# A change to a kernel

A Trainium2 kernel in raw Bass. Each change is traced through the code before it is run; then its result is given, and at the end why.

## The inputs

From the reference program:

~~~python
D_MODEL = 1024
BATCH = 1
SEQ = 512
DEPTH = 1
SB_HEADS = 8
SB_HEAD_DIM = 64
SB_WIDTH = SB_HEADS * SB_HEAD_DIM
SB_BLOCK = 128
GLA_HEADS = 4
GLA_DK = 64
GLA_DV = 128
GLA_KW = GLA_HEADS * GLA_DK
GLA_VW = GLA_HEADS * GLA_DV
GLA_RANK = 16
GLA_TAU = 16.0
GLA_CHUNK = 64
D_FF = 2816
CONV_WIDTH = 3
EPS = 1e-6
IN_SIZES = (SB_WIDTH, SB_WIDTH, SB_WIDTH,
            GLA_KW, GLA_KW, GLA_VW, GLA_VW,
            GLA_RANK,
            D_MODEL, D_MODEL)
IN_TOTAL = sum(IN_SIZES)
DEPTH_2 = 2
N_MIXERS = 2
N_A_LAYERS = (DEPTH_2 + 1) // 2
N_B_LAYERS = DEPTH_2 // 2
CHUNK = 128
GATE_WIDTH = D_MODEL
GATE_GROUPS = 8
GATE_GROUP_DIM = GATE_WIDTH // GATE_GROUPS
WINDOW_DILATIONS = ((128, 1), (512, 4), (2048, 16))
N_DIL_GROUPS = len(WINDOW_DILATIONS)
ATT_HEADS = 8
HEAD_DIM = 64
ATT_WIDTH = ATT_HEADS * HEAD_DIM
N_BUCKETS = 32
MAX_EXACT = N_BUCKETS // 2
REL_MAX_DISTANCE = max(w for w, _ in WINDOW_DILATIONS)
D_FF_2 = 4 * D_MODEL
NEG_INF = -1e30
def setup_inputs(seed=0):
    out = dict(first_inputs(seed))
    for name, value in second_inputs(seed + 1).items():
        if name != "x":
            out[name + "_2"] = value
    return out
def setup_inputs(seed=0):
    import zlib
    import numpy as np
    out = dict(_drawn_inputs(seed))
    spreads = {}
    factors = {'b_gate': 8.0,
     'b_alpha': 2.968,
     'gla_norm_g': 6.777,
     'norm_ffn_g': 3.176,
     'conv_b': 8.0,
     'a_ln_g_2': 2.889,
     'a_ln_b_2': 7.053}
    for name, (base, spread) in spreads.items():
        noise = np.random.default_rng([zlib.crc32(name.encode()), seed]).standard_normal(out[name].shape)
        drawn = base * np.exp(spread * noise) if base else spread * noise
        out[name] = __import__('jax').numpy.asarray(drawn.astype(out[name].dtype))
    for name, factor in factors.items():
        out[name] = (out[name] * factor).astype(out[name].dtype)
    return out
~~~

## The kernel

This version passes the check below. Parts that the changes do not touch are left out, as marked.

~~~python
import math
from contextlib import ExitStack
import numpy as np
import concourse.bass as bass
from concourse import mybir
F32 = mybir.dt.float32
F32R = mybir.dt.float32r
ALU = mybir.AluOpType
ACT = mybir.ActivationFunctionType
AX = mybir.AxisListType.X
P = 128
T = 512
D = 1024
KD = D // P
EPS = 1e-6
NT = T // P
FF = 2816
KF = FF // P
FF2 = 4096
SLOTS = 4
LOOK = SLOTS - 1
UT = 8
DH = 64
VG = 128
GCH = 64
TAU = 16.0
NEG = -1e30
OFF_Q, OFF_K, OFF_V = 0, 512, 1024
OFF_GQ, OFF_GK, OFF_GV, OFF_GR, OFF_GA = 1536, 1792, 2048, 2560, 3072
OFF_G0 = 3088
OFF_G1 = OFF_G0 + D
GLA_PLAN = [("q", 0), ("k", 0), ("va", 0), ("decay", 0), ("vb", 0), ("cumulate", 0), ("scale", 0), ("gate", 0), ("gate", 1),
            ("turn", 0), ("gate", 2), ("states", 0), ("q", 1), ("k", 1), ("decay", 1), ("cumulate", 1), ("outputs", 0), ("va", 1),
            ("scale", 1), ("vb", 1), ("norms", 0),
            ("gate", 3), ("turn", 1), ("gate", 4), ("states", 1), ("gate", 5), ("normed", 0), ("outputs", 1),
# ... lines 36 to 42 stand in the diff
STREAM = [("gla", N_GLA), ("sb", N_SB), ("branch", 8), ("wout", 8), ("ffin", 2 * KF), ("ffout", 3 * KD),
          ("cgv", 8), ("cgu", 8), ("cgout", 8),
          ("up00", 16), ("down00", 16), ("up01", 16), ("down01", 16),
          ("dil", 36), ("dilout", 4),
          ("up10", 16), ("down10", 16), ("up11", 16), ("down11", 16)]
U0 = {}
NU = 0
for _name, _n in STREAM:
    U0[_name] = NU
    NU += _n
A0 = {}
NA = 0
for _name, _n in [("ga", 1), ("gla", N_GLA), ("sb", N_SB), ("branch", 16), ("wout", 8), ("ffin", 2 * KF), ("ffout", 8),
                  ("cgu", 8), ("cgout", 8), ("up00", 16), ("down00", 8), ("up01", 16), ("down01", 8),
                  ("dil", 36), ("dilout", 12), ("up10", 16), ("down10", 8), ("up11", 16), ("down11", 8)]:
    A0[_name] = NA
    NA += _n
X_SPLITS = ["wout", "ffout", "cgout", "down01", "dilout"]
SQUARES = ["start", "wout", "ffout", "cgout", "down01", "dilout", "down11"]
NORMS = [n for n in SQUARES if n != "ffout"]
X0 = {n: KD * (i + 1) for i, n in enumerate(X_SPLITS)}
S0 = {n: KD * (i + (i > SQUARES.index("ffout"))) for i, n in enumerate(SQUARES)}
N0 = {n: i for i, n in enumerate(NORMS)}
R0 = {}
_n = 0
for _name, _c in [("ogla", 4), ("osb", 4), ("y", 8), ("ffin", KF), ("v", 4), ("ug", 8), ("up00", 16), ("up01", 16),
                  ("dilo", 4), ("up10", 16), ("up11", 16)]:
    R0[_name] = _n
    _n += _c
# ... lines 72 to 84 left out
START_HALVES = slice(0, UT * P // 2), slice(UT * P // 2, UT * P)
# ... lines 86 to 147 left out
HEAD_ROWS = slice(0, 64), slice(64, 128)
# ... lines 149 to 166 left out
def build(nc, wst, gaw, xT, prm, cst, wup, wsT, bs, rb, onehot, fdram, out):
    es = ExitStack()
    with es:
# ... lines 170 to 193 left out
        PS = es.enter_context(nc.psum_tensor("ps", [P, 8 * T], F32))
        def bank(b, n=1):
            return PS[:, b * T:(b + n) * T]
        with ExitStack() as m1:
# ... lines 198 to 201 left out
            with ExitStack() as m:
# ... lines 203 to 211 left out
                gatt = sb("gatt", [P, 2, T], F32, m)
                gt = sb("gt", [P, 8, T], F32, m)
                gqk = sb("gqk", [P, 4, T], F32R, m)
                gtok = sb("gtok", [P, 6, T], F32R, m)
                gatr = sb("gatr", [P, 4, T], F32R, m)
# ... lines 217 to 220 left out
            with ExitStack() as m:
                sqk = sb("sqk", [P, 4, T], F32R, m)
                svp = sb("svp", [P, 2, NT, P], F32R, m)
# ... lines 224 to 240 left out
        with ExitStack() as m:
# ... lines 242 to 245 left out
            vt = sb("vt", [P, NT, D], F32, m)
            vr = sb("vr", [P, 2, NT, D], F32R, m)
# ... lines 248 to 251 left out
            st6 = sb("st6", [P, NT, 2, 6], F32, m)
            mv = sb("mv", [P, NT, 4], F32, m)
# ... lines 254 to 257 left out
        with ExitStack() as m:
# ... lines 259 to 261 left out
            sA = sb("sA", [P, NT, 4, STATS], F32, m)
            sB = sb("sB", [P, NT, 4, STATS], F32, m)
            sP = sb("sP", [P, NT, 4, STATS], F32, m)
            cross = sb("cross", [P, 2, P], F32, m)
            factored = sb("factored", [P, 2, NT, 2 * DH], F32, m)
            own = sb("own", [P, 2, 2, P], F32, m)
            dqk = sb("dqk", [P, 3, 4, T], F32R, m)
            dvt = sb("dvt", [P, 3, NT, 4, DH], F32R, m)
# ... lines 270 to 272 left out
            cAB = sb("cAB", [P, 4, NT, 4, 2], F32, m)
            sb("behind_mlp", [P, 36 * T - 28 * T - 3 * NT * 4 * STATS - 6 * P - NT * 32], F32, m)
# ... lines 275 to 314 left out
        def half_cols(half):
            return slice(half * T // 2, (half + 1) * T // 2)
        def half_bank(half):
            return bank((A0["down11"] + KD - 1 + half) % 2)[:, 0:T // 2]
        def half_tiles(half):
            return range(half * NT // 2, (half + 1) * NT // 2)
# ... lines 321 to 373 left out
        s_dch = sem("vector_chain")
# ... lines 375 to 389 left out
        s_gpe = sem("gla_multiplied")
        s_gdv = sem("gla_vector_done")
        s_gac = sem("gla_scalar_done")
        s_gpo = sem("gla_masked")
        s_sqk = sem("sb_qk_split")
        s_spe = sem("sb_multiplied")
# ... lines 396 to 433 left out
        s_boh = sem("bias_one_hot_rounded")
        s_bmm = sem("bias_rows_multiplied")
        s_bdv = sem("bias_rows_copied")
        s_dqk = sem("dilated_qk_split")
        s_dtv = sem("dilated_v_transposed")
        s_dvs = sem("dilated_v_split")
        s_dlo = sem("dilated_logits_multiplied")
        s_dof = sem("dilated_outputs_complete")
        s_dsm = sem("dilated_own_sums_added")
        s_min = sem("dilated_maxima_compared")
        s_mex = sem("merge_factors_done")
        s_fac = sem("first_merge_factors_ready")
        s_pmr = sem("first_pairs_merged")
        s_dop = sem("dilated_projection_part")
        s_frw = sem("merge_factor_rows_spread")
        s_fml = sem("merge_factors_multiplied")
        s_dtr = sem("dilated_transposed")
        s_dpv = sem("dilated_values_multiplied")
        s_dad = sem("dilated_bias_added")
        s_dlg = sem("dilated_logits_done")
        s_dco = sem("dilated_sums_copied")
        s_dac = sem("dilated_exp_done")
        s_dhi = sem("dilated_probs_hi_done")
        s_dsp = sem("dilated_probs_split")
        s_perm = sem("dilated_rows_permuted")
        s_out = sem("out_stored")
        s_fin = sem("out_ready")
        s_half = sem("last_half_multiplied")
# ... lines 462 to 469 stand in the diff
            return pe.matmul(o, w[0], x[1], start=False, stop=done, **kw)
        def mm3_heads(pe, heads, first, done=()):
            for i, (a, b) in enumerate(((0, 0), (1, 0), (0, 1))):
# ... lines 473 to 479 stand in the diff
                if what == "ga":
                    sp.dma_start(gaf[:, :, :], gaw).then_inc(s_gld, 16)
                elif what == "x":
                    sp.dma_start(h[:, m, :], xT[m]).then_inc(s_h0[m], 16)
                else:
                    c = START_HALVES[what == "second"]
                    sp.dma_start(raw[:, m, c], wst[m][:, c]).then_inc(s_raw[m] if what == "second" else s_fld[m], 16)
            sp.wait_ge(s_split, 1)
            sp.dma_start(raw[:, 0, :], wst[2]).then_inc(s_raw[0], 16)
            sp.dma_start(con[:, :, :], cst[:, 0:2 * P].rearrange("p (a b) -> p a b", a=2)).then_inc(s_cst, 16)
            sp.dma_start(wu[:, :], wup).then_inc(s_pin, 16)
            sp.dma_start(smask[:, :], cst[:, 2 * P:2 * P + T]).then_inc(s_pin, 16)
            sp.wait_ge(s_split, 2)
            sp.dma_start(raw[:, 1, :], wst[3]).then_inc(s_raw[1], 16)
            for k in range(3):
                sp.dma_start(wux[2 * GA * k:2 * GA * (k + 1), :], wup[:, P:2 * P]).then_inc(s_wux, 16)
            with sp.Fori(0, (NU - 4) // 2, 1) as i:
                for j in range(2):
                    n = 4 + j
                    sp.wait_ge(s_split, at(n - 1, i, 2))
                    sp.dma_start(raw[:, n % 2, :], wst[2 * i + n]).then_inc(s_raw[n % 2], 16)
            for half in range(2):
                for m in range(0, KD, 2):
                    sp.wait_ge(s_fin, KD * half + m + 2)
                    sp.dma_start(out[m:m + 2, :, half_cols(half)].rearrange("k p t -> p k t"),
                                 h[:, m:m + 2, half_cols(half)]).then_inc(s_out, 16)
            sp.wait_ge(s_out, 16 * KD)
        @block.tensor
        def _(pe):
# ... lines 509 to 517 left out
            def dense(u, a, groups, xs, i=None, us=0, as_=0, tick=None, banks=(0, 1), free=False):
                flat = [(g, t) for g, ts in enumerate(groups) for t in ts]
                for n, (g, (j, t, k)) in enumerate(flat):
# ... lines 521 to 526 left out
                    ins = mm3(pe, bank(banks[(a + g) % len(banks)]), w_tile((u + j) % SLOTS, t), xs(k), first, end)
# ... lines 528 to 538 left out
            def two_units(u, a, xs, early, own=None):
                for ks in (range(early), range(early, UT)):
                    for j in range(2):
# ... lines 542 to 545 left out
                        for k in ks:
                            ins = mm3(pe, bank(own[j] if own else (a + j) % 2), w_tile((u + j) % SLOTS, k), xs(k), k == 0, k == UT - 1)
                        if ks[-1] == UT - 1:
                            ins.then_inc(s_unit, 1)
            def loop(name, turns, nu, groups, xs, made, count, before=None, done=0, early=0, own=None):
                u, a, g = U0[name], A0[name], len(groups)
                assert nu % SLOTS == 0 and g % 2 == 0 and done % g == 0
                if done:
# ... lines 554 to 568 left out
                with pe.Fori(max(1, done // g), turns, 1) as i:
# ... lines 570 to 572 left out
                return pe.matmul(o, onesr[:, :], lo_, start=False, stop=True)
            def norm(name):
                pe.wait_ge(s_ssp, N0[name])
                over_partitions(bank(7), ssr[:, 0, :], ssr[:, 1, :]).then_inc(s_nmm, 1)
            pe.wait_ge(s_wz, 1)
            for _ in range(WARM):
                pe.matmul(bank(7), sq[:, 0, 0:P], sq[:, 0, :], start=True, stop=True)
            for j, k in START_PRODUCTS:
                if j == "ga":
                    if k == 0:
                        pe.wait_ge(s_gas, 1)
                    pe.wait_ge(s_xhi, k + 1)
                    pe.matmul(bank(GA_BANK), ga_weights(k), xhi[:, k, :], start=k == 0, stop=False)
                    pe.wait_ge(s_x, k + 1)
                    ins = pe.matmul(bank(GA_BANK), ga_weights(k), xlo[:, k, :], start=False, stop=k == KD - 1)
                    if k == KD - 1:
                        ins.then_inc(s_gam, 1)
                else:
                    if k == 0:
                        pe.wait_ge(s_fsp, j + 1)
                    if k == KD // 2:
                        unit_ready(j)
                    ins = mm3(pe, bank(START_BANKS.get(j, A0["gla"])), w_tile(j, k), x_tile(k), k == 0, k == KD - 1)
                    if k == KD - 1:
                        ins.then_inc(s_unit, 1)
            def start_norm():
                pe.wait_ge(s_fss, 1)
                over_partitions(bank(7), ssr[:, 0, :], ssr[:, 1, :]).then_inc(s_nmm, 1)
            def decay(p):
# ... lines 602 to 608 stand in the diff
                    pe.wait_ge(s_free, A0["ga"] + 1)
                    pe.matmul(bank(7), wu[:, 0:P], ga[:, :], start=True, stop=True).then_inc(s_gdm, 1)
            def turn(p):
                pe.wait_ge(s_free, A0["gla"] + GLA_UNITS.index(("vb", p)) + 1)
                pe.wait_ge(s_gdc, 3 * p + 3)
                if p:
                    pe.wait_ge(s_gdv, 8)
                    pe.wait_ge(s_gac, 2)
                for n, src in enumerate((gt[:, 7, :], gf[:, 2, :], gf[:, 3, :])):
                    for t in range(NT):
                        ins = pe.transpose(bank(2 + n)[:, t * P:(t + 1) * P], src[:, t * P:(t + 1) * P], ident)
                    ins.then_inc(s_gpe, 1)
# ... lines 621 to 640 stand in the diff
                        pe.matmul(both, gtok[:, 2 + 2 * q, c], gatr[:, 2 * q:2 * q + 2, c], start=t % 2 == 0, stop=False,
                                  skip_group_check=True)
                        pe.matmul(both[:, 0, :], gtok[:, 3 + 2 * q, c], gatr[:, 2 * q, c], start=False, stop=True, skip_group_check=True)
                for n in range(1, 8) if q == 3 else ():
                    c = slice(n * GCH, (n + 1) * GCH)
                    half = slice((n % 2) * GCH, (n % 2 + 1) * GCH)
                    for x, r in enumerate(HEAD_ROWS):
                        pe.matmul(gla_out(x)[:, n // 2, :, half], gstr[r, 0, n, :], gqk[r, 0:2, c], start=False, stop=False,
                                  skip_group_check=True)
                    for x, r in enumerate(HEAD_ROWS):
                        ins = pe.matmul(gla_out(x)[:, n // 2, 0, half], gstr[r, 1, n, :], gqk[r, 0, c], start=False, stop=True,
                                        skip_group_check=True)
                        if n == 7:
                            ins.then_inc(s_gpe, 1)
            def norms(p):
                for x in range(2):
                    pe.wait_ge(s_gdv, 8 * p + 7 + x)
                    over_partitions(bank(5 + x), gatr[:, 2 * x, :], gatr[:, 2 * x + 1, :]).then_inc(s_gpe, 1)
            before = None
            for what, p in GLA_PLAN:
                if (what, p) in GLA_UNITS:
                    n = GLA_UNITS.index((what, p))
                    tick = None
                    if before == "outputs":
                        tick = lambda q: outputs(p_before, q)
                    elif (what, p) == NORMS_IN:
                        tick = lambda q: norms(0) if q == 1 else None
                    if n in START_BANKS and n > 1:
                        dense(U0["gla"] + n, A0["gla"] + n, full(1), x_tile, banks=(START_BANKS[n],) * 2, free=True,
                              tick=lambda q: start_norm() if q == 0 else None)
                    elif n in BEHIND_START:
                        if BEHIND_START[n]:
                            pe.wait_ge(s_free, BEHIND_START[n])
                        dense(U0["gla"] + n, A0["gla"] + n, full(1), x_tile, free=True,
                              tick=lambda q: decay(0) if n == 3 and q == 0 else None)
                    elif n > 1:
                        dense(U0["gla"] + n, A0["gla"] + n, full(1), x_tile, tick=tick)
                elif what == "decay":
                    if p:
                        decay(p)
                elif what == "turn":
                    turn(p)
                elif what == "states":
                    states(p)
                elif what == "norms" and p:
                    norms(p)
                before, p_before = what, p
            def branch(n, count=1):
                if n == 1:
                    pe.wait_ge(s_sbk, 8)
                for j in range(n - 1, n - 1 + count):
                    order = (2, 0, 1, 3) if j == 0 else range(4)
                    def tile(k):
                        if j == 0:
                            pe.wait_ge(s_r, R0["ogla"] + order.index(k) + 1)
                        return ogla_pair(k)
                    dense(U0["branch"] + j, A0["branch"] + 2 * j, [[(0, 4 * m + k, k) for k in order] for m in range(2)],
                          x_tile if j >= 4 else tile, banks=BRANCH_BANKS)
            for p in range(4):
                u, a = U0["sb"] + SB_PAIR * p, A0["sb"] + SB_PAIR * p
                def units(j, n=1):
                    dense(u + j, a + j, full(n), x_tile)
                def scores():
                    for j in (3, 2, 0, 1):
# ... lines 705 to 711 stand in the diff
                        pe.wait_ge(s_swl, 2 * p + 1)
                    for j in range(NT):
                        for c in range(j + 1):
                            o, i = CO[c] + P * (j - c), ZO[j] + P * c
                            ins = pe.transpose(turned_bank(p, x)[:, o:o + P], stick(x)[:, i:i + P], ident)
                    ins.then_inc(s_spe, 1)
                def products(p=p):
                    pe.wait_ge(s_swl, 2 * p + 2)
                    for x in range(2):
                        w_hi, w_lo = weights_pair(x)
                        for c in range(NT):
                            cols = slice(CO[c], CO[c] + T - P * c)
                            for part, w in enumerate((w_hi, w_lo)):
                                ins = pe.matmul(products_bank(p, x)[:, c * P:], svp[:, x, c, :], w[:, cols], start=c == 0 and part == 0,
                                                stop=part == 1, skip_group_check=True)
                    ins.then_inc(s_spe, 1)
                def values_turned():
                    pe.wait_ge(s_free, a + 3)
                    if p == 0:
                        pe.wait_ge(s_gac, 4)
                    for c in range(NT):
                        ins = pe.transpose(bank(5)[:, c * P:(c + 1) * P], svf[:, c * P:(c + 1) * P], ident)
                    ins.then_inc(s_spe, 1)
                if p == 0:
                    units(0, 3)
                dense(u + SB_R, a + SB_R, full(1), x_tile,
                      tick=lambda q: products_before() if q == 0 and p else values_turned() if q == 1 else None)
                products_before = products
# ... lines 740 to 769 left out
            def token_sums():
                pe.wait_ge(s_ss, S0["ffout"] + 2 * KD)
                for n, src in enumerate((ssum2, ssum)):
                    for t in range(NT):
                        ins = pe.matmul(bank(7)[:, NT * n + t:NT * n + t + 1], src[:, t * P:(t + 1) * P], ones[:, 0:1],
                                        start=n == 0 and t == 0, stop=True, skip_group_check=True)
                ins.then_inc(s_cts, 1)
            def spread():
                pe.wait_ge(s_ctk, 1)
                for n in range(2):
                    for t in range(NT):
                        ins = pe.matmul(bank(7 - n)[:, t * P:(t + 1) * P], rtk[:, NT * n + t:NT * n + t + 1].to_broadcast([P, P]), ident,
                                        start=t == 0, stop=True, skip_group_check=True)
                ins.then_inc(s_csp, 1)
            def positions_mixed(g):
# ... lines 785 to 790 left out
                c = slice(g * P, (g + 1) * P)
                for t in range(NT):
                    both = mixed_halves(g)[:, t, :, :]
                    pe.matmul(both, vr[:, 0, t, c], wsr[:, :, g, :], start=t % 2 == 0, stop=False, skip_group_check=True)
                    ins = pe.matmul(both[:, 0, :], vr[:, 1, t, c], wsr[:, 0, g, :], start=False, stop=True, skip_group_check=True)
                ins.then_inc(s_spa, 1)
            for f in range(2):
                for j in range(4):
                    u = U0["cgv"] + 4 * f + j
                    unit_ready(u)
                    for kk in range(2):
# ... lines 802 to 804 left out
                        for t in range(NT):
# ... lines 806 to 809 left out
                            c = slice(t * P, (t + 1) * P)
                            ins = mm3(pe, bank(CG_BANKS[f][t]), (xhi[:, k, c], xlo[:, k, c]),
# ... lines 812 to 847 left out
            def last_sums(half):
                tiles = half_tiles(half)
                for part, (made, count, src) in enumerate(((s_ss, S0["down11"] + KD - 1, ssum),
                                                           (s_sqd, S0["down11"] + KD + half, sq[:, (KD - 1) % 2, :]))):
                    pe.wait_ge(made, count)
                    for t in tiles:
                        ins = pe.matmul(bank(7)[:, t:t + 1], src[:, t * P:(t + 1) * P], ones[:, 0:1], start=part == 0 and t == tiles[0],
                                        stop=part == 1, skip_group_check=True)
                ins.then_inc(s_nmm, 1)
            def last_spread(half):
                tiles = half_tiles(half)
                pe.wait_ge(s_rb, N0["down11"] + 1 + half)
                for t in tiles:
                    ins = pe.matmul(bank(6)[:, t * P:(t + 1) * P], rtok[:, t:t + 1].to_broadcast([P, P]), ident, start=t == tiles[0],
                                    stop=True, skip_group_check=True)
                ins.then_inc(s_rbb, 1)
            def last_down(groups, xs):
# ... lines 865 to 869 left out
                for half in range(2):
                    if half:
                        pe.wait_ge(s_free, a + KD - 1)
                    for k in range(2 * UT):
# ... lines 874 to 876 left out
                        ins = mm3(pe, half_bank(half), w_tile(n % SLOTS, k % UT), [x[:, half_cols(half)] for x in xs(k)],
# ... lines 878 to 886 left out
            def logits(n):
# ... lines 888 to 892 left out
                rows = [slice(0, 64), slice(64, 128)]
                if part:
                    c = slice(T - (t + 1) * P, T - t * P)
                    k0 = (t - 1) * P if t else 0
                    blocks = [(2, c, slice(k0, (t + 1) * P), slice(0 if t else P, 2 * P))]
                else:
                    blocks = [(o, slice((3 - t) * P, (4 - t) * P), slice(t * P, (t + 1) * P), slice(o * P, (o + 1) * P)) for o in range(2)]
                for i, (o, q, k, c) in enumerate(blocks):
                    for a, b in ((0, 2), (1, 2), (0, 3)):
                        for x, r in enumerate(rows):
                            ins = pe.matmul(logit_half(n)[:, x, c], dqk[r, o, a, q], dqk[r, o, b, k],
                                            start=n % 2 == 0 and i == 0 and (a, b) == (0, 2), stop=b == 3, skip_group_check=True)
                ins.then_inc(s_dlo, 1)
            def turned(n):
# ... lines 907 to 909 left out
                for x in range(2):
                    for j in range(first_col(n) // P, 2):
                        c = slice(j * P, (j + 1) * P)
                        ins = pe.transpose(step_bank(n)[:, x, c], dp[:, n % 2, x, c], ident)
                ins.then_inc(s_dtr, 1)
            def sums(n):
# ... lines 916 to 923 left out
                for x in range(2):
                    for j in range(first_col(n) // P, 2):
                        o, kt = (2, t - 1 + j) if part else (j, t)
                        c = slice(x * 256 + j * P, x * 256 + (j + 1) * P)
                        both = bank(6)[:, x * 256:(x + 1) * 256].rearrange("p (h c) -> p h c", h=2)
                        ins = pe.matmul(both, dvt[:, o, kt, 2 * x:2 * x + 2, :].rearrange("p b d -> p (b d)"), dpt[:, n % 2, :, c],
                                        start=x == 0 and j == first_col(n) // P, stop=j == 1, skip_group_check=True)
                ins.then_inc(s_dpv, 1)
            def v_turned(v):
# ... lines 933 to 937 left out
                for t in range(NT):
# ... lines 939 to 941 left out
            def out_part(m):
# ... lines 943 to 952 left out
                for k in range(3):
# ... lines 954 to 956 left out
                    ins = mm3(pe, part_bank(m), w_tile(u % SLOTS, f), out_pair(k), k == 0, k == 2 and m < 4)
# ... lines 958 to 961 left out
            def factor_rows(p, part):
# ... lines 963 to 969 left out
                for t in range(NT):
# ... lines 971 to 999 left out
            for m in LAST_PARTS:
                if m < 4:
                    acc_wait(A0["dilout"] + 4 + m)
                ins = mm3(pe, part_bank(m), w_tile(u % SLOTS, m), out_pair(3), m < 4, True)
                ins.then_inc(s_dop if m != LAST_PARTS[-1] else s_unit, 1)
            def first_up_units():
                u, a = U0["up10"], A0["up10"]
                def tile(j, k):
                    ins = mm3(pe, up_bank(j), w_tile((u + j) % SLOTS, k), x_tile(k), k == 0, k == KD - 1)
# ... lines 1009 to 1030 left out
        def _(act):
# ... lines 1032 to 1080 left out
                    act.wait_ge(s_raw[m] if what == "second" else s_fld[m], 16)
                    act.activation(whi[:, m, c], raw[:, m, c], ACT.Copy).then_inc(s_hi if what == "second" else s_fhi, 1)
                if (what, m) in SQUARE_BEHIND:
                    first_square(SQUARE_BEHIND[what, m])
            hi(2 - LOOK)
            first_square(6)
            first_square(7)
            act.wait_ge(s_gam, 1)
            hi(0)
            rms("start")
            before = None
            for what, p in GLA_PLAN:
                if (what, p) in GLA_UNITS:
                    if GLA_UNITS.index((what, p)):
                        hi(U0["gla"] + GLA_UNITS.index((what, p)))
                elif what == "decay":
                    ba = par[:, C_BA + p:C_BA + p + 1]
                    act.wait_ge(s_gdm, p + 1)
                    if p:
                        act.wait_ge(s_gdc, 3 * p)
                    chain(act.activation(gt[:, 1, :], bank(7), ACT.Abs, bias=ba))
                    chain(act.activation(gt[:, 1, :], gt[:, 1, :], ACT.Exp, scale=-1.0))
                    act.activation(gt[:, 1, :], gt[:, 1, :], ACT.Ln, bias=1.0).then_inc(s_gad, 1)
                elif (what, p) == ("turn", 0):
                    act.wait_ge(s_wux, 48)
                    act.wait_ge(s_free, A0["ga"] + 1)
                    act.activation(wur[:, :], wux[:, :], ACT.Copy)
                    act.activation(gar[0:2 * GA, :], ga[:, :], ACT.Copy)
                    act.activation(gar[4 * GA:6 * GA, :], ga[:, :], ACT.Copy).then_inc(s_gah, 1)
# ... lines 1110 to 1116 stand in the diff
                elif what == "norms":
                    for x in range(2):
                        act.wait_ge(s_gpe, 11 * p + 10 + x)
                        if p:
                            act.wait_ge(s_gdn, x + 1)
                        act.activation(grm[:, x, :], bank(5 + x), ACT.Sqrt, bias=eps[:, 0:1], scale=1.0 / VG).then_inc(s_gac, 1)
                if before == "outputs":
                    for x in range(2):
                        act.wait_ge(s_gpe, 11 * p_before + 8 + x)
                        act.activation(o_gla[:, 2 * p_before + x, :].rearrange("p (t c) -> p t c", c=P), gla_out(x)[:, :, 0, :],
                                       ACT.Copy).then_inc(s_goc, 1)
                before, p_before = what, p
            for j in range(3):
                hi(U0["sb"] + j)
            def outputs_swapped(p):
                act.wait_ge(s_spe, 6 * p + 6)
                if p:
                    act.wait_ge(s_sob, p)
                act.activation(swapped[0:DH, :], products_bank(p, 0)[DH:P, :], ACT.Copy)
                act.activation(swapped[DH:P, :], products_bank(p, 1)[0:DH, :], ACT.Copy).then_inc(s_swp, 1)
            def weights_hi(p, x):
                act.wait_ge(s_spe, 6 * p + 4 + x)
                act.activation(weights_pair(x)[0], turned_bank(p, x)[:, 0:CW], ACT.Copy).then_inc(s_swh, 1)
            for p in range(4):
                u = U0["sb"] + SB_PAIR * p
                E = 6 * p
                def sigmoids(x):
                    act.wait_ge(s_spe, E + 2 + x)
# ... lines 1145 to 1202 left out
            for n, e in enumerate((eps2, eps)):
                act.activation(rtk[:, NT * n:NT * n + NT], bank(7)[:, NT * n:NT * n + NT], ACT.Sqrt, bias=e[:, 0:1], scale=1.0 / D).then_inc(s_ctr, 1)
# ... lines 1205 to 1207 left out
            for f in range(2):
# ... lines 1209 to 1212 left out
                for t in range(NT):
# ... lines 1214 to 1299 left out
            def attend(tick):
                if tick in OUT_HI_AT:
                    hi(U0["dilout"] + OUT_HI_AT[tick])
                if tick in SUMS_AT:
# ... lines 1304 to 1307 left out
                    for x, r in enumerate(HEAD_ROWS):
                        act.activation(own[r, n % 2, :, :], sum_parts(x)[r, :, :], ACT.Copy)
                        ins = act.activation(cross[r, n % 2, :], sum_parts(x)[HEAD_ROWS[1 - x], 0, :], ACT.Copy)
# ... lines 1311 to 1348 left out
        def _(dve):
# ... lines 1350 to 1362 left out
            def sums_split(name):
                dve.wait_ge(s_ss, S0[name] + KD)
                split(ssr[:, 0, :], ssr[:, 1, :], ssum[:, :], s_ssp)
# ... lines 1366 to 1369 left out
            def split(hi_, lo_, src, sem_=None):
                chain(dve.tensor_copy(hi_, src))
                ins = dve.tensor_tensor(lo_, src, hi_.bitcast(F32), ALU.subtract)
                if sem_ is None:
                    chain(ins)
                else:
                    ins.then_inc(sem_, 1)
# ... lines 1377 to 1419 left out
            lo(2 - LOOK)
            dve.wait_ge(s_cst, 16)
            chain(dve.tensor_copy(onesr[:, :], ones))
            for n in range(5, KD):
                first_sum(n)
            dve.wait_ge(s_ss, KD)
            dve.wait_ge(s_gam, 1)
            split(ssr[:, 0, :], ssr[:, 1, :], ssum[:, :], s_fss)
            lo(0)
            inverse_rms("start")
            dve.wait_ge(s_gam, 1)
            dve.tensor_tensor(ga[:, :], bank(GA_BANK)[0:2 * GA, :], rbc[0:2 * GA, :], ALU.mult).then_inc(s_free, 1)
            def normed(f):
                dve.wait_ge(s_gac, f + 1)
                o = o_gla[:, f, :]
                chain(dve.reciprocal(grm[:, f % 2, :], grm[:, f % 2, :]))
                dve.scalar_tensor_tensor(o, o, par[:, C_GG + f:C_GG + f + 1], grm[:, f % 2, :], ALU.mult, ALU.mult).then_inc(s_gdn, 1)
            def outputs(p):
                for x in range(2):
                    dve.wait_ge(s_goc, 2 * p + x + 1)
                    o = o_gla[:, 2 * p + x, :]
                    o4 = o.rearrange("p (t c) -> p t c", c=P)
                    chain(dve.tensor_tensor(o4, gla_out(x)[:, :, 1, :], o4, ALU.add))
                    chain(dve.tensor_tensor(gatt[:, x, :], o, o, ALU.mult))
                    split(gatr[:, 2 * x, :], gatr[:, 2 * x + 1, :], gatt[:, x, :], s_gdv)
            before = None
            for what, p in DVE_GLA_PLAN:
                E = 11 * p
# ... lines 1448 to 1454 stand in the diff
                        if n:
                            lo(U0["gla"] + n)
                        rows(U0["gla"] + n, A0["gla"] + n, dst, b=START_BANKS.get(n))
                elif what == "cumulate":
                    if p == 0:
                        dve.wait_ge(s_pin, 32)
                    ba = par[:, C_BA + p:C_BA + p + 1]
                    dve.wait_ge(s_gad, 2 * p + 1)
                    chain(dve.tensor_scalar(gt[:, 0, :], bank(7), ba, 0.0, ALU.add, ALU.min))
                    chain(dve.tensor_tensor(gt[:, 0, :], gt[:, 0, :], gt[:, 1, :], ALU.subtract))
                    cum = gt[:, 2, :]
                    dve.tensor_tensor_scan(cum, smask[:, :], gt[:, 0, :], 0.0, ALU.mult, ALU.add).then_inc(s_gdc, 1)
                    dve.wait_ge(s_gdc, 3 * p + 1)
                    c3 = cum.rearrange("p (n c) -> p n c", c=GCH)
                    lastc = c3[:, :, GCH - 1:GCH].to_broadcast([P, 8, GCH])
                    dve.tensor_tensor(gt[:, 3, :].rearrange("p (n c) -> p n c", c=GCH), lastc, c3, ALU.subtract).then_inc(s_gdc, 1)
                elif what == "scale":
                    dve.wait_ge(s_gad, 2 * p + 2)
                    dve.wait_ge(s_free, A0["gla"] + GLA_UNITS.index(("k", p)) + 1)
                    chain(dve.scalar_tensor_tensor(gt[:, 0, :], gf[:, 0, :], DH ** -0.5, gt[:, 4, :], ALU.mult, ALU.mult))
                    split(gqk[:, 0, :], gqk[:, 1, :], gt[:, 0, :])
                    chain(dve.tensor_tensor(gt[:, 1, :], gf[:, 1, :], gt[:, 5, :], ALU.mult))
                    split(gqk[:, 2, :], gqk[:, 3, :], gt[:, 1, :])
                    dve.tensor_tensor(gt[:, 7, :], gf[:, 1, :], gt[:, 6, :], ALU.mult).then_inc(s_gdc, 1)
                elif what == "turn":
                    for n in range(3):
                        dve.wait_ge(s_gpe, E + 1 + n)
                        split(gtok[:, 2 * n, :], gtok[:, 2 * n + 1, :], bank(2 + n), s_gdv)
                    for x in range(2):
                        dve.wait_ge(s_gpe, E + 4 + x)
                        dve.tensor_copy(gatt[:, x, :], bank(5 + x)).then_inc(s_gat, 1)
                elif what == "states":
                    if p == 0:
                        dve.wait_ge(s_gah, 1)
                        dve.tensor_tensor(gar[2 * GA:4 * GA, :], ga[:, :], gar[0:2 * GA, :].bitcast(F32), ALU.subtract).then_inc(s_gal, 1)
# ... lines 1490 to 1495 stand in the diff
                            ds = sbank(x, n - 1)[r, :]
                            if n == 1:
                                chain(dve.tensor_copy(gst[r, 1, :], ds))
                            else:
# ... lines 1500 to 1508 stand in the diff
                    outputs(p_before)
                before, p_before = what, p
            def qk(u, a, p, which=(0, 1), ahead=True):
                for j in which:
                    if ahead:
                        lo(u + j)
                    dve.wait_ge(s_unit, u + j + 1)
                    if p:
                        dve.wait_ge(s_spe, 6 * p - 3)
                    dst = sq[:, j, :]
                    dve.scalar_tensor_tensor(dst, bank((a + j) % 2), DH ** -0.5 if j == 0 else 1.0, rbc[:, :], ALU.mult,
                                             ALU.mult).then_inc(s_free, 1)
                    dve.wait_ge(s_free, a + j + 1)
                    split(sqk[:, 2 * j, :], sqk[:, 2 * j + 1, :], dst, s_sqk)
            qk(U0["sb"], A0["sb"], 0)
            lo(U0["sb"] + 2)
            rows(U0["sb"] + 2, A0["sb"] + 2, svf[:, :])
            def output(p):
                dve.wait_ge(s_swp, p + 1)
                o = o_sb[:, p, :] if p < 3 else swapped[:, :]
                dve.tensor_tensor(o[0:DH, :], products_bank(p, 0)[0:DH, :], swapped[0:DH, :], ALU.add)
                ins = dve.tensor_tensor(o[DH:P, :], products_bank(p, 1)[DH:P, :], swapped[DH:P, :], ALU.add)
                if p < 3:
                    ins.then_inc(s_sob, 1)
                else:
                    chain(ins)
            def weights_lo(p, x):
                w_hi, w_lo = weights_pair(x)
                dve.wait_ge(s_swh, 2 * p + x + 1)
                dve.tensor_tensor(w_lo, turned_bank(p, x)[:, 0:CW], w_hi.bitcast(F32), ALU.subtract).then_inc(s_swl, 1)
            for p in range(4):
                u, a = U0["sb"] + SB_PAIR * p, A0["sb"] + SB_PAIR * p
                E = 6 * p
                def values_split():
                    dve.wait_ge(s_spe, E + 1)
                    vv = bank(5).rearrange("p (c d) -> p c d", d=P)
                    for x in range(2):
                        d, other = HEAD_ROWS[x], HEAD_ROWS[1 - x]
# ... lines 1547 to 1571 left out
                if p == 3:
                    split(*ogla_pair(2), o_gla[:, 2, :], s_r)
                    dve.wait_ge(s_spe, E + 3)
                    for k in range(2):
                        split(*ogla_pair(k), o_gla[:, k, :], s_r)
                lo(u + SB_G)
                if p == 3:
                    gate_rows()
                    split(*ogla_pair(3), o_gla[:, 3, :], s_r)
# ... lines 1581 to 1598 left out
            for j in range(KD):
# ... lines 1600 to 1604 left out
                if j == 2:
                    dve.wait_ge(s_sob, 3)
                    for k in range(3):
                        split(xhi[:, k, :], xlo[:, k, :], o_sb[:, k, :], s_r)
# ... lines 1609 to 1614 left out
                if j >= 4:
                    lo(u)
                    for m in range(2):
                        f = 2 * j + m - KD
                        dve.wait_ge(s_yad, f + 1)
                        split(yr[:, 0, f, :], yr[:, 1, f, :], yf[:, m, :], s_r)
                if j == 2:
                    output(3)
                    split(xhi[:, 3, :], xlo[:, 3, :], swapped[:, :], s_r)
# ... lines 1624 to 1630 left out
            def hidden_tile(m, i=None):
# ... lines 1632 to 1648 left out
                split(hid[:, 0, k, :], hid[:, 1, k, :], gl[:, m, :], s_r)
# ... lines 1650 to 1665 left out
            split(wsr[:, 0, :, :], wsr[:, 1, :, :], wsf[:, :, :], s_wsr)
            def statistics(f, t):
                dve.wait_ge(s_cac, NT * f + t + 1)
# ... lines 1669 to 1679 left out
            for t in range(NT):
                statistics(1, t)
            for t in range(NT):
# ... lines 1683 to 1702 left out
            def gated(g):
# ... lines 1704 to 1709 left out
                row = bsb[:, g:g + 1, :].to_broadcast([P, NT, P])
# ... lines 1711 to 1742 left out
            def mlp(layer, g):
                for half in range(2):
# ... lines 1745 to 1749 left out
                    def up_split(m, i=None):
                        dve.wait_ge(s_ms, at(k0 + m + 1, i, 4))
                        k = m if i is None else i * 4 + m
                        split(mh[:, 0, k, :], mh[:, 1, k, :], ms[:, m % 2, :], s_r)
# ... lines 1754 to 1758 left out
                    if layer == 0:
                        for m in range(first):
                            up_unit(m, bank(THIRD_BANK if m == 2 else (A0[up] + m) % 2))
                            if m == 5 and half == 0:
# ... lines 1763 to 1767 left out
                                split(b_hi, b_lo, groups, s_bhi)
# ... lines 1769 to 1808 left out
            def out_of_bank(k):
# ... lines 1810 to 1826 left out
                split(dqk[:, o, 2 * j, :], dqk[:, o, 2 * j + 1, :], dst, s_dqk)
# ... lines 1828 to 1834 left out
            def weights(p):
# ... lines 1836 to 1845 left out
                for part, c in enumerate((c2, c1)):
                    c, r = (v.unsqueeze(3).to_broadcast([P, NT, 2, DH]) for v in (c, c3))
# ... lines 1848 to 1866 left out
            def outputs_split(j):
# ... lines 1868 to 1872 left out
                split(*out_pair(j), oM[:, ::-1], s_r)
# ... lines 1874 to 1891 left out
            def attend(tick):
# ... lines 1893 to 1900 left out
                if tick in V_SPLIT_AT:
# ... lines 1902 to 1905 left out
                    split(dvt[:, v % 3, :, 0::3, :], dvt[:, v % 3, :, 1:3, :], bank(7).rearrange("p (t x d) -> p t x d", x=2, d=DH), s_dvs)
# ... lines 1907 to 1964 left out
        def _(pool):
# ... lines 1966 to 1979 left out
            for p in range(2):
                for x in range(2):
                    pool.wait_ge(s_gat, 2 * p + x + 1)
                    a3 = gatt[:, x, :].rearrange("p (t c) -> p t c", c=P)
                    chain(pool.affine_select(out=a3, in_=a3, pattern=[[0, NT], [1, P]], compare_op=ALU.is_ge, fill=0.0,
                                             base=0, channel_multiplier=-1))
                    pool.memset(a3[0:GCH, :, GCH:P], 0.0).then_inc(s_gpo, 1)
            pool.wait_ge(s_gdn, 2)
            chain(pool.memset(restart[:, :], 0.0))
            for j in range(NT):
# ... lines 1990 to 1993 left out
            for p in range(4):
                for x in range(2):
                    pool.wait_ge(s_sbk, 2 * p + x + 1)
                    for j in range(NT):
                        d = stick_and_keep(x, slice(ZO[j] + P * j, ZO[j] + P * j + P))
# ... lines 1999 to 2021 left out
            for n in range(STEPS):
# ... lines 2023 to 2028 left out
                if n % 8 == 3:
                    pool.wait_ge(s_dac, n + 1)
                    for t in range(NT):
# ... lines 2032 to 2066 left out
def stream(a):
    w = a["w_in"][0]
    first = {"q": lambda p: OFF_GQ + P * p, "k": lambda p: OFF_GK + P * p, "va": lambda p: OFF_GV + 2 * P * p,
             "vb": lambda p: OFF_GV + 2 * P * p + P, "gate": lambda f: OFF_G0 + P * f}
# ... lines 2071 to 2129 left out
~~~

## The check

Each version is built for the chip and then run in the instruction-level simulator with its race detector on. The run must end, and the outputs must be finite and agree with the reference within bounds. A version can fail by a data race, a semaphore race, a deadlock, NaN or inf, wrong values, a read of memory that it has not written, or a refusal by the build. The simulator fills memory that was never written with NaN and refuses most reads of bytes that still belong to an earlier tile.

## Change 1, to the kernel above

~~~diff
--- before.py
+++ after.py
@@ -36,7 +36,7 @@
             ("gate", 6), ("normed", 1), ("gate", 7), ("norms", 1)]
 DVE_GLA_PLAN = GLA_PLAN[:4] + [("cumulate", 0), ("vb", 0)] + GLA_PLAN[6:]
 NORMS_IN = ("gate", 3)
-ROWS_FIRST = ("vb", 0)
+ROWS_FIRST = ("vb", 0), ("vb", 1)
 GLA_UNITS = [e for e in GLA_PLAN if e[0] in ("q", "k", "va", "vb", "gate")]
 N_GLA, N_SB = len(GLA_UNITS), 24
 SB_R, SB_G, SB_Q, SB_V, SB_PAIR = 3, 4, 6, 8, 6
@@ -462,8 +462,10 @@
         block = es.enter_context(nc.Block())
         def gla_out(x):
             return bank((5, 2)[x], 2).rearrange("p (t h c) -> p t h c", h=2, c=P)
+        def state_pair(n):
+            return bank((2, 3, 4, 7)[2 * (n % 2) + n // 4])[:, (n // 2 % 2) * 2 * P:(n // 2 % 2 + 1) * 2 * P].rearrange("p (x d) -> p x d", x=2)
         def sbank(x, n):
-            return bank((2, 3, 4, 7)[2 * x + n % 2])[:, (n // 2) * P:(n // 2 + 1) * P]
+            return state_pair(n)[:, x, :]
         def mm3(pe, o, w, x, first, done, **kw):
             pe.matmul(o, w[0], x[0], start=first, stop=False, **kw)
             pe.matmul(o, w[1], x[0], start=False, stop=False, **kw)
@@ -473,7 +475,7 @@
                 for x, (o, w, v) in enumerate(heads):
                     ins = pe.matmul(o, w[a], v[b], start=first and i == 0, stop=i == 2, skip_group_check=True)
                     if i == 2 and done:
-                        ins.then_inc(done[0], 1)
+                        ins.then_inc(*done)
         @block.sync
         def _(sp):
             for what, m in START_ORDER:
@@ -602,7 +604,7 @@
                 if p == 0:
                     pe.wait_ge(s_pin, 32)
                 if p:
-                    pe.wait_ge(s_gdv, 4)
+                    pe.wait_ge(s_gdv, 6)
                     pe.wait_ge(s_gal, 2)
                     pe.matmul(bank(7), wur[:, :], gar[:, :], start=True, stop=True).then_inc(s_gdm, 1)
                 else:
@@ -621,20 +623,19 @@
                 for t in range(NT):
                     c = slice(t * P, (t + 1) * P)
                     mm3_heads(pe, [(bank(5 + x)[:, c], (gqk[r, 2, c], gqk[r, 3, c]), (gqk[r, 0, c], gqk[r, 1, c]))
-                                   for x, r in enumerate(HEAD_ROWS)], t == 0, (s_gpe,) if t == NT - 1 else ())
+                                   for x, r in enumerate(HEAD_ROWS)], t == 0, (s_gpe, 1) if t == NT - 1 else ())
             def states(p):
                 pe.wait_ge(s_gdv, 8 * p + 3)
-                for x in range(2):
-                    for n in range(7):
-                        r = slice(64 * (n % 2), 64 * (n % 2) + 64)
-                        c = slice((n // 2) * P, (n // 2 + 1) * P)
-                        ins = mm3(pe, sbank(x, n),
-                                  (gtok[r, 0, c], gtok[r, 1, c]), (gtok[r, 2 + 2 * x, c], gtok[r, 3 + 2 * x, c]),
-                                  n < 2, True, skip_group_check=True)
-                    ins.then_inc(s_gpe, 1)
+                def chunk(n):
+                    r = slice(64 * (n % 2), 64 * (n % 2) + 64)
+                    c = slice((n // 2) * P, (n // 2 + 1) * P)
+                    return state_pair(n), (gtok[r, 0, c], gtok[r, 1, c]), (gtok[r, 2:6:2, c], gtok[r, 3:6:2, c])
+                for n in range(0, 6, 2):
+                    mm3_heads(pe, [chunk(n), chunk(n + 1)], n != 2)
+                mm3_heads(pe, [chunk(6)], False, (s_gpe, 2))
             def outputs(p, q):
                 if q < 2:
-                    pe.wait_ge(s_gdv, 8 * p + 5 + q)
+                    pe.wait_ge(s_gdv, 8 * p + (6 if q else 4))
                     for t in range(NT):
                         c = slice(t * P, (t + 1) * P)
                         both = gla_out(q)[:, t, :, :]
@@ -705,7 +706,7 @@
                         q, k = slice(j * P, (j + 1) * P), slice(0, (j + 1) * P)
                         mm3_heads(pe, [(bank(2 + 3 * x, 3)[:, ZO[j]:ZO[j] + P * (j + 1)],
                                         (sqk[r, 0, q], sqk[r, 1, q]), (sqk[r, 2, k], sqk[r, 3, k])) for x, r in enumerate(HEAD_ROWS)],
-                                  j != 0, (s_spe,) if j == 1 else ())
+                                  j != 0, (s_spe, 1) if j == 1 else ())
                 def weights_turned(x):
                     pe.wait_ge(s_swt, 2 * p + x + 1)
                     if x and p == 3:
@@ -1110,7 +1111,7 @@
                 elif what == "cumulate":
                     act.wait_ge(s_gdc, 3 * p + 2)
                     if p:
-                        act.wait_ge(s_gdv, 4)
+                        act.wait_ge(s_gdv, 6)
                     act.activation(gt[:, 4, :], gt[:, 2, :], ACT.Exp, scale=1 / TAU)
                     act.activation(gt[:, 5, :], gt[:, 2, :], ACT.Exp, scale=-1 / TAU)
                     act.activation(gt[:, 6, :], gt[:, 3, :], ACT.Exp, scale=1 / TAU).then_inc(s_gad, 1)
@@ -1448,7 +1449,7 @@
                 if (what, p) in GLA_UNITS:
                     n = GLA_UNITS.index((what, p))
                     dst = gate(p) if what == "gate" else gf[:, ("q", "k", "va", "vb").index(what), :]
-                    if (what, p) == ROWS_FIRST:
+                    if (what, p) in ROWS_FIRST:
                         rows(U0["gla"] + n, A0["gla"] + n, dst, b=START_BANKS.get(n))
                         lo(U0["gla"] + n)
                     else:
@@ -1490,6 +1491,9 @@
                         dve.tensor_tensor(wur[4 * GA:6 * GA, :], wux[4 * GA:6 * GA, :], wur[4 * GA:6 * GA, :].bitcast(F32),
                                           ALU.subtract).then_inc(s_gal, 1)
                     for x in range(2):
+                        dve.wait_ge(s_gpo, 2 * p + x + 1)
+                        split(gatr[:, 2 * x, :], gatr[:, 2 * x + 1, :], gatt[:, x, :], s_gdv)
+                    for x in range(2):
                         r = slice(64 * x, 64 * x + 64)
                         dve.wait_ge(s_gpe, E + 6 + x)
                         for n in range(1, 8):
@@ -1500,9 +1504,6 @@
                                 chain(dve.scalar_tensor_tensor(gst[r, n, :], gst[r, n - 1, :], gt[r, 4, n * GCH - 1:n * GCH], ds,
                                                                ALU.mult, ALU.add))
                     split(gstr[:, 0, 1:8, :], gstr[:, 1, 1:8, :], gst[:, 1:8, :], s_gdv)
-                    for x in range(2):
-                        dve.wait_ge(s_gpo, 2 * p + x + 1)
-                        split(gatr[:, 2 * x, :], gatr[:, 2 * x + 1, :], gatt[:, x, :], s_gdv)
                 elif what == "normed":
                     normed(p)
                 if before == "outputs":
~~~

### Trace

1. The diff in order.
- `ROWS_FIRST` becomes two entries and the vector test becomes `in`: order of `rows` and `lo` at ("vb", 1).
- `state_pair(n)` is new and `sbank(x, n)` reads through it: banks 2, 3, 4, 7.
- `mm3_heads` uses `ins.then_inc(*done)`; its callers pass `(s_gpe, 1)`, `(s_spe, 1)` and `(s_gpe, 2)`.
- `decay(1)` on PE waits `s_gdv` 6, was 4.
- `states(p)` on PE: four `mm3_heads` calls with 256-column outputs, one increment of 2.
- `outputs` on PE: waits `8p+4` (q=0) and `8p+6` (q=1), were 5 and 6.
- ACT `cumulate` with p=1 waits `s_gdv` 6, was 4.
- DVE `states`: the `gatr` splits move ahead of the recurrence and the `gstr` split.

2. Addresses of `state_pair`. The index is `2*(n%2)+n//4`. n=0 gives bank 2 columns 0:256, n=2 bank 2 columns 256:512, n=4 bank 3 0:256, n=6 bank 3 256:512. n=1 gives bank 4 0:256, n=3 bank 4 256:512, n=5 bank 7 0:256. No two overlap, and each fits one 2 KiB bank. DVE reads `sbank(x, n-1)` for n=1..7, so chunks 0..6, all of them written.

3. Operands. `gtok[r, 2:6:2, c]` picks planes 2 and 4, the hi halves of both value tiles; `gtok[r, 3:6:2, c]` picks 3 and 5, the lo halves. The old code used `2+2x` and `3+2x`, the same planes. The moving shape is [64, 2, 128], the output [128, 2, 128], and the weights `gtok[r, 0, c]` and `gtok[r, 1, c]` are [64, 128]. N=256 is within 512. Both planes lie in one tensor on the same partitions, and the step stays in a free dimension. `mm3_heads` forms (0,0), (1,0), (0,1), the same three products.

4. Start flags against written bits. First call, n=0: `first` is True, so banks 2 and 4 each get one start at i=0. Second call, n=2: `n != 2` is False; chunks 2 and 3 go to the other columns of banks 2 and 4. The Trainium skill's PSUM page says a start clears the whole bank's bits for the quadrants written and that a clear bit means overwrite, so these begin correctly. Third call, n=4: starts on banks 3 and 7. Last, chunk 6: False, bank 3 columns 256:512, bits clear. Does a start land on a bank with a group still open? The starts on 3 and 7 precede any other state write there, and those on 2 and 4 come first of all. Sums are right.

5. Row tiles. Even chunks use partitions 0:64 and odd chunks 64:128, interleaved. The same page forbids different row tiles from writing one bank at once. Even chunks touch only banks 2 and 3, odd ones only 4 and 7. Separate throughout.

6. Old contents of those banks. `turn` transposes into 2, 3, 4, and DVE splits them for `s_gdv` 8p+1..8p+3; `states` waits `8 * p + 3`. Bank 7 holds the decay product, read by ACT (Abs) and by DVE (`tensor_scalar` in cumulate). `turn` waits `s_gdc` 3p+3, the last increment of scale, which follows both readers through `s_gad`. Bank 7 is free.

7. `s_gpe` counts. For p=0: transposes 1..3, scores 4 and 5 (two heads, one each), states 5 to 7, outputs 8 and 9, norms 10 and 11. The last call has one head, so `i == 2` fires once with 2. DVE waits `E + 6 + x`, that is 6 and 7; both pass only after chunk 6. Base E=11 still holds for p=1: 12..16, then 18. Is 2 on a matmul legal? The overview says compute semaphores increment by 1, while DMA takes 16; whether an amount of 2 on an engine instruction is refused, no printed line shows. `then_inc` carries the amount explicitly. PE completes matmuls in order, so the earlier chunks have landed too. A residual doubt remains.

8. `s_gdv` counts. p=0: turn 1..3, `gatr` 4 and 5, `gstr` 6, outputs 7 and 8. p=1: 9..11, 12, 13, 14, 15, 16. `norms` waits `8 * p + 7 + x`, and `turn(1)` waits 8: both unchanged and right.

9. PE `outputs`, q=0, waits 4: it reads `gatr[:, 0:2, c]`, written by the first split. It writes banks 5 and 6. Is bank 6 still being read by DVE's copy to `gatt[:, 1, :]`? That copy stands in DVE `turn`, ahead of the split that yields 4, and the PSUM page states VectorE's queue is strict FIFO; `output(p)` likewise puts only its second instruction on `s_sob`. The following DVE chained waits also stand between. Meanwhile DVE may still read banks 2, 3, 4, 7 for states, disjoint from 5 and 6. Closed.

10. q=1 waits 6: `gatr` 2 and 3 are ready at 5, and `gla_out(1)` is banks 2 and 3, which still hold states until the recurrence ends. 6 is the `gstr` split, after every `sbank` read. q=3 reads `gstr` behind that same wait. A wait of 5 would have raced; 6 is what stands.

11. `decay(1)` rewrites bank 7. Chunk 5 there is read at n=6 of the recurrence, before count 6. Its wait is 6. ACT `cumulate` for p=1 overwrites `gt[:, 4, :]`, whose columns the recurrence reads as scalars; it also waits 6. Both former 4s meant `gstr`, and both moved. No cycle arises: DVE reaches 6 without needing decay(1), since states(0) precedes ("q", 1) in its plan.

12. Earlier `gatr` write, p=1. The prior readers are `norms(0)` matmuls (`s_gpe` 10, 11), run inside gate 3. DVE passed `s_gpe` 12..16 in `turn` 1 first, so they are over. The split reads `gatt` after `s_gpo` 2p+x+1, from Pool's last memset. `gatt` for p=1 comes from the copies in the same turn.

13. Can the moved `s_gpo` wait hang? Of other engines, Pool for (p, x) waits only for `s_gat` 2p+x+1, incremented in DVE `turn`, which precedes. Between p=0 and p=1 Pool has no other such wait. Lines 1966 to 1979 are left out, but the p=0 wait was needed before by the same DVE queue. PE `states` needs only 8p+3, so it does not wait on the splits either.

14. ("vb", 1): `rows` before `lo`. The prologue runs `lo(2 - LOOK)` then `lo(0)`, so `lo(n)` handles unit n+3. `rows` waits for unit n, whose split came with `lo(n-3)`. PE before that unit needs `s_gdv` 6 for outputs(0), already issued by DVE, and bank releases of older units, also issued. The deferred split serves unit n+3 and its raw slot, not needed by unit n. The bodies of `rows` and `lo` are left out; the ordering holds on the printed calls. `gf[:, 3, :]` was last read by turn(0), behind `s_gpe` 3, which DVE passed.

15. Other callers of `mm3_heads`: scores with `(s_gpe, 1)` or `()`, stick logits with `(s_spe, 1)` or `()`; the states calls without a tuple use the default `()`. An empty tuple is false, so nothing unpacks wrongly.

16. Weighing. All counts, banks and start flags agree. The riskiest new access is PE's write of banks 2 and 3 in outputs q=1 against DVE's state reads, closed by `8 * p + (6 if q else 4)`. The remaining doubts are the increment of 2 and the unseen bodies. The forecast is a pass.

Verdict before the run: it passes the check (chance of passing: 87 in 100).

### Result

The version passed the check. It also gave the right result on a Trainium2 chip.

## Why change 1 passed

A near version failed with a data race:

~~~text
PsumBankConflict: PSUM bank conflict (core 0): PE WRITE(ps) and the earlier DVE READ(ps) both use PSUM bank 2, partitions 0-31, and nothing orders them: the earlier instruction is DVE instruction #128 and engine PE is only synchronized with DVE instructions through #125.
[cut]
~~~

From that version to this one:

~~~diff
--- before.py
+++ after.py
@@ -636,5 +636,5 @@
             def outputs(p, q):
                 if q < 2:
-                    pe.wait_ge(s_gdv, 8 * p + 4 + q)
+                    pe.wait_ge(s_gdv, 8 * p + (6 if q else 4))
                     for t in range(NT):
                         c = slice(t * P, (t + 1) * P)
@@ -643,6 +643,4 @@
                                   skip_group_check=True)
                         pe.matmul(both[:, 0, :], gtok[:, 3 + 2 * q, c], gatr[:, 2 * q, c], start=False, stop=True, skip_group_check=True)
-                if q == 3:
-                    pe.wait_ge(s_gdv, 8 * p + 6)
                 for n in range(1, 8) if q == 3 else ():
                     c = slice(n * GCH, (n + 1) * GCH)
~~~

The easiest place to break is PE's `outputs` at q=1. It writes `gla_out(1)`, banks 2 and 3, where `states` left chunks 0, 2, 4 and 6.

Before the change `s_gdv` reached 8p+4 at the `gstr` split and 8p+5, 8p+6 at the `gatr` splits, so both old waits of `outputs` lay behind the recurrence. Now the `gatr` splits give 8p+4 and 8p+5 and run ahead of it; only 8p+6, on the `gstr` split, follows every DVE read of `sbank`. `8 * p + (6 if q else 4)` holds q=1 back to that count. q=0 may start at 8p+4, because banks 5 and 6 hold no state and DVE copied them earlier in `turn`.

The near version waited `8 * p + 4 + q`, so q=1 passed at 8p+5. Its message names a PE write and an earlier DVE read of bank 2, with PE synchronized only through DVE #125 while the read is #128. Likely #125 ends the second `gatr` split and #128 is a state read. Its count 8p+6 came only at q == 3, after the write. The passing version waits for it at q=1, so the later wait could go.

The deciding rule comes from the message and the Trainium skill's PSUM page: two engines on one bank and quadrant need an ordering. Here the code's semaphore count supplies it.

The trace in hindsight. The forecast was right. Step 10 decided it: "A wait of 5 would have raced; 6 is what stands", and the near version raced on bank 2 with a wait of 8p+5, that is 13, at q=1 for p=1. Steps 8 and 11 supply the count: 1 to 3 for `turn`, 4 and 5 for `gatr`, 6 for `gstr`. The increment of 2 doubted in step 7 is settled by the build and the chip run, in this kernel. Step 14 rested partly on the left-out bodies of `rows` and `lo`; the pass supports its conclusion for this version without showing those lines.

To carry over. When a change moves increments of one counting semaphore past each other, recompute for each waiter which instruction now makes its number, and check that this number still follows the last read of every PSUM bank the waiter overwrites, not only the data it reads.
